# A change to a kernel

A Trainium2 kernel in raw Bass. Each change is traced through the code before it is run; then its result is given, and at the end why.

## The inputs

From the reference program:

~~~python
D_MODEL = 2048
BATCH = 1
SEQ = 256
DEPTH = 1
D_MIX = D_MODEL
SSD_WIDTH = D_MIX // 2
ATT_WIDTH = D_MIX - SSD_WIDTH
SSD_HEAD_DIM = 64
SSD_HEADS = SSD_WIDTH // SSD_HEAD_DIM
SSD_GROUPS = 2
SSD_STATE = 128
SSD_CHUNK = 128
CONV_WIDTH = 4
CONV_CH = SSD_WIDTH + 2 * SSD_GROUPS * SSD_STATE
ATT_HEAD_DIM = 64
ATT_HEADS = ATT_WIDTH // ATT_HEAD_DIM
ATT_KV_HEADS = 4
ATT_GROUP = ATT_HEADS // ATT_KV_HEADS
KV_WIDTH = ATT_KV_HEADS * ATT_HEAD_DIM
CMP_BLOCK = 32
CMP_STRIDE = 16
CMP_HIDDEN = 256
SEL_BLOCK = 64
N_SELECT = 16
WINDOW = 512
Q_BLOCK = 128
N_BRANCH = 3
ROPE_THETA = 500000.0
ROPE_DIM = ATT_HEAD_DIM // 4
D_FF = -((-8 * D_MODEL) // (3 * 256)) * 256
NORM_EPS = 1e-6
NEG_INF = -1e30
FORCE_SCORE = 1e4
IN_WIDTHS = (SSD_WIDTH, CONV_CH, SSD_HEADS, ATT_WIDTH, KV_WIDTH, KV_WIDTH, KV_WIDTH, KV_WIDTH, KV_WIDTH, KV_WIDTH, ATT_HEADS * N_BRANCH)
D_IN = sum(IN_WIDTHS)
A_HEAD_DIM = 128
A_WIDTH = D_MODEL // 2
A_HEADS = A_WIDTH // A_HEAD_DIM
A_CHUNK = 64
def setup_inputs(seed=0):
    out = dict(first_inputs(seed))
    for name, value in second_inputs(seed + 1).items():
        if name != "x":
            out[name + "_2"] = value
    return out
def setup_inputs(seed=0):
    import zlib
    import numpy as np
    out = dict(_drawn_inputs(seed))
    spreads = {}
    factors = {'conv_b': 3.892,
     'cmp_pe_k': 8.0,
     'b_fox_f_2': 6.386,
     'hgrn_norm_w_2': 6.011,
     'norm_mix_post_2': 3.464,
     'norm_ffn_pre_2': 3.327,
     'norm_ffn_post_2': 4.973}
    for name, (base, spread) in spreads.items():
        noise = np.random.default_rng([zlib.crc32(name.encode()), seed]).standard_normal(out[name].shape)
        drawn = base * np.exp(spread * noise) if base else spread * noise
        out[name] = jnp.asarray(drawn.astype(out[name].dtype))
    for name, factor in factors.items():
        out[name] = (out[name] * factor).astype(out[name].dtype)
    return out
~~~

## The kernel

This version passes the check below. Parts that the changes do not touch are left out, as marked.

~~~python
import numpy as np
import concourse.bass as bass
from concourse import mybir
from contextlib import ExitStack
P = 128
D = 2048
T = 256
KT = D // P
CH = 512
FF = 5632
NCH = FF // CH
GROUPS = [(0, 4), (4, 8), (8, 11)]
# ... lines 13 to 16 left out
LEVELS = [64, 32, 16, 8, 4, 2, 1]
# ... lines 18 to 29 left out
class Engine:
    def __init__(self, sem):
        self.sem, self.n, self.queue, self.seen = sem, 0, [], {}
    def do(self, fn, inc=True):
# ... lines 34 to 36 left out
    def wait(self, *marks):
        for m in marks:
            if m is not None and self.seen.get(m[0].name, 0) < m[1]:
                self.seen[m[0].name] = m[1]
                self.queue.append((m, None))
    def last(self):
        return (self.sem, self.n) if self.n else None
    def play(self, eng):
        for fn, inc in self.queue:
            if inc is None:
                eng.wait_ge(fn[0], fn[1])
            else:
                ins = fn(eng)
                if inc:
                    ins.then_inc(self.sem, 1)
def build(nc, ins, out, tap=None):
    F = mybir.dt.float32
# ... lines 54 to 58 left out
    MUL, ADD, SUB, MAX, MIN = ALU.mult, ALU.add, ALU.subtract, ALU.max, ALU.min
    ctx = ExitStack()
    with ctx:
        def sb(name, shape, dt=F):
            return ctx.enter_context(nc.sbuf_tensor(name, shape, dt))
        def sem(name):
            return ctx.enter_context(nc.semaphore(name))
        raw = sb("raw", [P, NRAW, 1024])
        whi = sb("whi", [P, NSPL, 1024], R)
        wlo = sb("wlo", [P, NSPL, 1024], R)
        xhi = sb("xhi", [P, KT, T], R)
        xlo = sb("xlo", [P, KT, T], R)
        h = sb("h", [P, 2, D])
        scr = sb("scr", [P, 2, D])
# ... lines 73 to 78 stand in the diff
        hhi = sb("hhi", [P, KT, T], R)
        hlo = sb("hlo", [P, KT, T], R)
        ps = ctx.enter_context(nc.psum_tensor("ps", [P, 8, 512], F))
        def C(name, rows=P):
            o, w = OFF[name]
            return cst[0:rows, o:o + w]
        V = Engine(sem("s_dve"))
        A = Engine(sem("s_act"))
        E = Engine(sem("s_pe"))
        S = Engine(sem("s_sp"))
# ... lines 89 to 95 left out
        def W_(o, *shape):
            n = int(np.prod(shape))
            ap = W[:, o:o + n]
            if len(shape) == 2:
                return ap.rearrange("p (a b) -> p a b", a=shape[0])
            if len(shape) == 3:
                return ap.rearrange("p (a b c) -> p a b c", a=shape[0], b=shape[1])
            if len(shape) == 4:
                return ap.rearrange("p (a b c d) -> p a b c d", a=shape[0], b=shape[1], c=shape[2])
            return ap
# ... lines 106 to 116 left out
        def act(o, i, f=ACT.Copy, w=(), own=True, **kw):
            A.wait(*w)
            if own:
                A.wait(A.last())
            return A.do(lambda e: e.activation(o, i, f, **kw))
        def tt(o, a, b, op, w=(), own=True):
            V.wait(*w)
            if own:
                V.wait(V.last())
            return V.do(lambda e: e.tensor_tensor(o, a, b, op))
        def ts(o, a, s1, s2, op0, op1=None, w=()):
            V.wait(*w, V.last())
            if op1 is None:
                return V.do(lambda e: e.tensor_scalar(o, a, s1, None, op0))
            return V.do(lambda e: e.tensor_scalar(o, a, s1, s2, op0, op1))
# ... lines 132 to 137 left out
        def vcopy(o, a, w=()):
            V.wait(*w, V.last())
            return V.do(lambda e: e.tensor_copy(o, a))
        def mm(o, l, r, start=True, stop=True, inc=False, w=(), skip=False):
            E.wait(*w)
            return E.do(lambda e: e.matmul(o, l, r, start=start, stop=stop, skip_group_check=skip), inc)
        def tp(o, i, inc=False, w=()):
            E.wait(*w)
            k = i.shape[0]
# ... lines 147 to 168 stand in the diff
            marks = [V.last(), A.last(), E.last()]
            for e in (V, A, E):
                e.wait(*marks)
        items = []
        def item(name, src, kind, ks, ncols, opnd="x", rawonly=False):
            items.append(dict(name=name, src=src, kind=kind, ks=ks, nc=ncols, op=opnd, raw=rawonly))
        def kpairs(a, b):
            return [[k, k + 1] for k in range(a, b, 2)]
        w_in1, w_n1, cmp1, w_outd, gu1, dn1 = (ins[n] for n in ("w_in1", "w_n1", "cmp1", "w_out1", "gu1", "dn1"))
        names = ["k", "q0", "q1", "v", "c", "x0", "x1", "x2", "z0", "z1"]
        kinds = dict(k="feat", q="feat", v="tok", c="feat", x="feat", z="tok")
# ... lines 180 to 186 stand in the diff
        for c in range(4):
            item(f"1oa{c}", w_outd[c][4:8], "tok", kpairs(0, 8), CH, "h")
        for c in range(4):
            item(f"1os{c}", w_outd[c][0:4], "tok", kpairs(8, 16), CH, "h")
        def ffn_items(b, gu, dn):
            for g, (c0, c1) in enumerate(GROUPS):
                for c in range(c0, c1):
                    item(f"{b}fg{c}", gu[0][c], "tok", kpairs(0, KT), CH)
                    item(f"{b}fu{c}", gu[1][c], "tok", kpairs(0, KT), CH)
                for c in range(4):
                    item(f"{b}fd{g}_{c}", dn[c][2 * c0:2 * c1], "tok", kpairs(0, 4 * (c1 - c0)), CH, "h")
        ffn_items(1, gu1, dn1)
        w_in2 = ins["w_in2"]
        names = (["af0", "af1", "aq0", "aq1", "ai0", "ai1", "ag0", "ag1", "bq0", "bq1", "bk0", "bk1", "bv0", "bv1"]
                 + [f"ga{c}" for c in range(4)] + [f"gb{c}" for c in range(4)])
# ... lines 202 to 208 stand in the diff
            item(f"2ub{c}", ins["w_up"][1][c], "tok", kpairs(8, 16), CH)
        for c in range(4):
            item(f"2o{c}", ins["w_o"][c], "tok", kpairs(0, KT), CH, "h")
        ffn_items(2, ins["gu2"], ins["dn2"])
        units = []
        for it in items:
            it["first"] = len(units)
            for u, ks in enumerate(it["ks"]):
                units.append(dict(item=it, u=u, ks=ks, src=it["src"][u], n=len(ks) * it["nc"]))
        state = dict(dma=0, split=0, nraw={})
        def pump_dma(upto=10 ** 9):
            while state["dma"] < min(len(units), upto):
# ... lines 221 to 228 left out
                S.queue.append((lambda e, u=u, slot=slot: e.dma_start(raw[:, slot, 0:u["n"]], u["src"]).then_inc(s_raw[slot], 16), False))
# ... lines 230 to 232 left out
        def pump_split(upto):
            while state["split"] <= min(upto, len(units) - 1):
# ... lines 235 to 245 left out
                lo = tt(wlo[:, s, 0:n], raw[:, r, 0:n], whi[:, s, 0:n].bitcast(F), SUB, w=(hi, split_free[s]), own=False)
# ... lines 247 to 253 left out
        later = []
        def due(n):
            for t in [t for t in later if t[0] <= n]:
                later.remove(t)
                t[1]()
        pe_units = [0]
        pair_at = [0]
        held = []
        def run_item(it, evac, defer=False):
# ... lines 263 to 265 left out
            hi_t, lo_t = opnds[it["op"]]
            nU = len(it["ks"])
            ncol = it["nc"]
            for ui in range(nU):
# ... lines 270 to 272 left out
                pump_dma()
                if ui == 0:
                    E.wait(*pair_free[pair])
                if it["raw"]:
                    E.wait(u["landed"])
# ... lines 278 to 288 stand in the diff
                    E.wait(u["hi"])
                    s = u["slot"]
                    wh = whi[:, s, 0:u["n"]].rearrange("p (k n) -> p k n", n=ncol)
                    wl = wlo[:, s, 0:u["n"]].rearrange("p (k n) -> p k n", n=ncol)
                    nk = len(u["ks"])
                    for kk, k in enumerate(u["ks"]):
# ... lines 295 to 301 stand in the diff
                                xl_ = lo_t[:, k, tb * 128:tb * 128 + 128]
                                mm(o, xl_, wh[:, kk, :], start=f0, stop=False)
                                mm(o, xh_, wh[:, kk, :], start=False, stop=False)
                                last = mm(o, xh_, wl[:, kk, :], start=False, stop=l0, w=(u["lo"],),
                                          inc=(kk == nk - 1 and tb == 1))
                        else:
                            for ct in range(4):
                                o = banks[ct // 2][:, (ct % 2) * 256:(ct % 2) * 256 + 256]
                                wh_ = wh[:, kk, ct * 128:ct * 128 + 128]
                                wl_ = wl[:, kk, ct * 128:ct * 128 + 128]
                                mm(o, wh_, hi_t[:, k, :], start=(f0 and ct % 2 == 0), stop=False, skip=True)
                                mm(o, wh_, lo_t[:, k, :], start=False, stop=False, skip=True)
                                last = mm(o, wl_, hi_t[:, k, :], start=False, stop=l0, skip=True, w=(u["lo"],),
                                          inc=(kk == nk - 1 and ct == 3))
                    split_free[s] = last
                pe_units[0] += 1
                if ui == nU - 1:
                    if defer:
                        def put_off(pair=pair, banks=banks, last=last):
                            pair_free[pair] = list(evac(it, banks, last))
                        held.append(put_off)
# ... lines 323 to 327 left out
        def run(names, evac, side=None, ratio=1, defer=False):
            for nm in names:
                it = items[item_at[0]]
                item_at[0] += 1
                assert it["name"] == nm, (it["name"], nm)
                for _ in run_item(it, evac, defer):
                    for _ in range(ratio):
                        if side is not None:
                            next(side, None)
# ... lines 337 to 347 left out
        def chain(*gens):
            for g in gens:
                yield from g
        junk = W_(WN - 512, 512)
        ones = C("OS")[:, 0:128]
        class Row:
            def __init__(self, width, chunks):
                self.width, self.parts, self.rs, self.m = width, small(2, chunks), small(2), None
            def add(self, tb, c, src, w):
                self.m = act(junk[:, 0:src.shape[1]], src, ACT.Square, accum_out=self.parts[:, tb, c:c + 1], w=w)
            def finish(self):
                p, r = self.parts, self.rs
# ... lines 360 to 362 left out
                else:
                    m = vcopy(r, p[:, :, 0], w=(m,))
                m = ts(r, r, 1.0 / self.width, EPS, MUL, ADD, w=(m,))
                m = act(r, r, ACT.Sqrt, w=(m,))
                self.m = vdo(lambda e: e.reciprocal(r, r), w=(m,))
# ... lines 368 to 382 stand in the diff
            A.wait(*prior)
            V.wait(*prior)
            if wcols is None:
                pv = pb.rearrange("p (a b) -> p a b", a=2)
                hi = act(hi_t[:, k:k + 2, :], pv, w=(m,), own=False)
                lo = tt(lo_t[:, k:k + 2, :], pv, hi_t[:, k:k + 2, :].bitcast(F), SUB, w=(hi,), own=False)
            else:
                for j in range(2):
                    hi = act(hi_t[:, k + j, :], pb[:, j * 256:j * 256 + 256], w=(m,), scale=wcols(k + j), own=False)
                for j in range(2):
                    lo = stt(lo_t[:, k + j, :], pb[:, j * 256:j * 256 + 256], wcols(k + j), hi_t[:, k + j, :].bitcast(F), MUL, SUB, w=(hi,))
            opnd_ready[dst][k] = opnd_ready[dst][k + 1] = (hi, lo)
            return (hi, lo)
        def tiles_T(dst, k, col, marks, wcols=None, prior=(), src=scr):
            b = B.get()
            pb = B.ap(b)
            for j in range(2):
                for tb in range(2):
                    m = tp(pb[:, j * 256 + tb * 128:j * 256 + tb * 128 + 128], src[:, tb, col + j * 128:col + j * 128 + 128],
                           inc=(j == 1 and tb == 1), w=marks)
            ms = evac_split(dst, k, pb, m, wcols, prior)
            B.put(b, *ms)
            return m
# ... lines 406 to 409 left out
        def load_bcw(i, marks):
            def go():
                S.wait(*marks)
                S.queue.append((lambda e: e.dma_start(bcw, ins["wb"][i]).then_inc(s_bc, 16), False))
# ... lines 414 to 417 left out
        def ffn(b, acc_first, row, done, side=None, before=()):
# ... lines 419 to 432 left out
                def transposes():
                    for j in range(0, 4, 2):
                        fst["h_free"] = tiles_T("h", 4 * (c - g0) + j, j * 128, (ms[-1],), prior=(fst.get("down"),), src=Hb)
                later.append((pe_units[0] + 2, transposes))
                return ms
            def ev_down(it, banks, last):
# ... lines 439 to 442 left out
                for tb in range(2):
# ... lines 444 to 446 left out
                    else:
                        ms.append(tt(o, o, banks[tb], ADD, w=(last, A.last() if g == 1 and not acc_first else None)))
# ... lines 449 to 451 left out
            for g, (c0, c1) in enumerate(GROUPS):
                for c in range(c0, c1):
                    run([f"{b}fg{c}"], ev_gate, side)
                    run([f"{b}fu{c}"], ev_up)
                run([f"{b}fd{g}_{c}" for c in range(4)], ev_down)
        qf = W_(0, 8, T)
        qr = W_(2048, 8, T)
        kr = W_(4096, 4, T)
        vt = W_(5120, 2, CH)
        xT = W_(6144, 12, T)
        sz = W_(9216, 2, 1024)
        kraw = W_(11264, 4, T)
        ckv = W_(12288, 4, T)
        flat = W_(13312, 2, 16, 60)
        hid = W_(15232, 2, 2, 60)
        hrep = W_(15472, 2, 240)
        BD = W_(15952, 2, CH)
        SX = W_(16976, 512)
# ... lines 470 to 475 stand in the diff
        flat_ready = []
        gs = small(2, 48)
        dt = small(2, 16)
        aa = small(2, 16)
        zsum = small(24, 4)
# ... lines 481 to 484 left out
        sp = [small(32) for _ in range(4)]
        ec = small(48)
        R1 = {}
        def ev_feat(dst, row, scale=None):
            def ev(it, banks, last):
                n = int(it["name"][-1]) if it["name"][-1].isdigit() else 0
                ms = []
                for b in range(2):
                    o = dst[:, n * 4 + 2 * b:n * 4 + 2 * b + 2, :]
                    pv = banks[b].rearrange("p (a b) -> p a b", a=2)
                    if scale is None:
                        ms.append(tt(o, pv, RB2, MUL, w=(last, R1["RB"])))
                    else:
                        ms.append(stt(o, pv, scale, RB2, MUL, MUL, w=(last, R1["RB"])))
                R1[it["name"]] = ms[-1]
                return ms
# ... lines 501 to 534 left out
        def attend(tasks):
# ... lines 536 to 538 left out
            for i in range(n + 4):
# ... lines 540 to 544 left out
                if 1 <= i < n + 1:
# ... lines 546 to 556 left out
                    A.wait(V.last(), pm_free[i % 2])
# ... lines 558 to 565 left out
                if 3 <= i < n + 3:
# ... lines 567 to 570 left out
                    E.wait(t["pt"])
# ... lines 572 to 586 left out
        def attention1():
            E.wait(R1["rope"], R1["1v"])
# ... lines 589 to 632 left out
        def compressed():
# ... lines 634 to 657 left out
            for tb in range(2):
# ... lines 659 to 688 left out
                for gp in range(2):
                    mt = tp(pb[0:120, gp * 128:gp * 128 + 128], PMs[0][:, gp * 120:gp * 120 + 120], inc=(gp == 1), w=(m,))
# ... lines 691 to 693 left out
                for gp in range(2):
# ... lines 695 to 699 left out
                    B.put(b, m2)
                    tt(att_o(tb, gp), att_o(tb, gp), rt, ADD, w=(m2,))
                yield
        def flatten():
            pes = [C("pek"), C("pev")]
            for kv in range(2):
                for par in range(2):
                    p0 = par * 64
                    for jp in range(2):
                        for q in range(2):
                            for hq in range(2):
                                src = ckv[p0:p0 + 64, kv * 2 + hq, :].rearrange("p (i j) -> p i j", j=16)
                                c0 = (2 * hq + par) * 15
                                o = flat[jp * 64:jp * 64 + 64, kv, 8 * q:8 * q + 8, c0:c0 + 15]
                                i_ = src[:, q:q + 15, jp:16:2].rearrange("p i j -> p j i")
                                pe = pes[kv][p0:p0 + 64, 16 * q + jp:16 * q + 16:2].unsqueeze(2).to_broadcast([64, 8, 15])
                                m = tt(o, i_, pe, ADD, w=(R1["1c"],), own=False)
                    if kv == 1 and par == 1:
                        flat_ready.append(m)
# ... lines 719 to 731 stand in the diff
                m = act(gs[:, tb, :], banks[tb][:, 16:64], ACT.Sigmoid, w=(last, rowA.m), scale=rowA.rs[:, tb:tb + 1])
                ms.append(stt(dt[:, tb, :], banks[tb][:, 0:16], rowA.rs[:, tb:tb + 1], C("dtb"), MUL, ADD, w=(m,)))
            d32 = dt.rearrange("p a b -> p (a b)")
            m = softplus(d32, d32, 32, w=(V.last(),))
            e = act(ec[:, 0:16], C("alog"), ACT.Exp)
            m = ts(ec[:, 0:16], ec[:, 0:16], -1.0, None, MUL, w=(e,))
            tt(aa, dt, bc(ec[:, 0:16], 1, [P, 2, 16]), MUL, w=(m,))
            R1["1g"] = V.last()
            R1["1ga"] = A.last()
            return ms
        def ev_conv(it, banks, last):
# ... lines 743 to 745 left out
            for b in range(2):
                ms.append(tt(CT[:, 2 * b:2 * b + 2, :], banks[b].rearrange("p (a b) -> p a b", a=2), RB2, MUL,
                             w=(last, R1["RB"], R1.get("tap0"))))
            first = [None] * 4
            def taps(j):
# ... lines 751 to 754 left out
                if j > 0:
                    t = n * 4 + j - 1
                    o = xT[:, t, :]
                    for q in range(1, 4):
                        m = stt(o[:, q:T], CT[:, j - 1, 0:T - q], cw[:, t * 4 + 3 - q:t * 4 + 4 - q], o[:, q:T], MUL, ADD, w=(first[j - 1],))
                    if j == 4:
                        R1["taps", n] = m
            for j in range(5):
                later.append((pe_units[0] + 1 + j, lambda j=j: taps(j)))
            return ms
        def ev_z(it, banks, last):
            n = int(it["name"][-1])
            ms = [act(sz[:, tb, n * 512:n * 512 + 512], banks[tb], ACT.Silu, w=(last, rowA.m), scale=rowA.rs[:, tb:tb + 1]) for tb in range(2)]
# ... lines 768 to 772 left out
        xe = W_(15360, 1024)
        st = W_(16384, 2, 512)
        cbm = W_(17408, 4, 128)
        UA = W_(17920, 2, 4, 128)
        EE = W_(18944, 2, 4, 128)
# ... lines 778 to 796 stand in the diff
                    b = B.get()
                    pb = B.ap(b)
                    for j in range(4):
                        m = tp(pb[:, j * 128:j * 128 + 128], xT[:, 4 * q + j, tb * 128:tb * 128 + 128], inc=(j == 3), w=(R1["1x2"],))
                    a = act(xs[:, tb, q * 512:q * 512 + 512], pb, w=(m,))
                    B.put(b, a)
                yield
            b = B.get()
            pb = B.ap(b)
            for g in range(2):
                m = tp(pb[:, g * 128:g * 128 + 128], xT[:, 8 + g, 0:128], inc=(g == 1))
            mb = act(Bt, pb[:, 0:256], w=(m,))
            B.put(b, mb)
# ... lines 810 to 812 left out
            b = B.get()
            pb = B.ap(b)
            mm(pb[:, 0:16], C("OS")[:, 128:256], aa[:, 0, :], w=(R1["1g"],))
            m = mm(pb[:, 16:32], C("U"), aa[:, 1, :], inc=True)
            m = act(ec[:, 16:48], pb[:, 0:32], ACT.Exp, w=(m,))
            B.put(b, m)
# ... lines 819 to 824 stand in the diff
                m = mm(pb, Bt[:, g * 128:g * 128 + 128], xe[:, g * 512:g * 512 + 512], inc=True, w=(mxe, mb))
                a = act(st[:, g, :], pb, w=(m,))
                B.put(b, a)
            yield
            for g in range(2):
                b = B.get()
                pb = B.ap(b)
                m = mm(pb, xT[:, 10 + g, 128:256], st[:, g, :], inc=True, w=(a,))
                m = tt(ys[:, 1, g * 512:g * 512 + 512].rearrange("p (h d) -> p h d", h=8), pb.rearrange("p (h d) -> p h d", h=8),
                       bc(ec[:, 32 + 8 * g:40 + 8 * g], 2, [P, 8, 64]), MUL, w=(m,))
                B.put(b, m)
            b = B.get()
            pb = B.ap(b)
            for c in range(2):
                for g in range(2):
                    m = mm(pb[:, (2 * c + g) * 128:(2 * c + g) * 128 + 128], xT[:, 8 + g, c * 128:c * 128 + 128],
                           xT[:, 10 + g, c * 128:c * 128 + 128], inc=(c == 1 and g == 1))
            mcb = tt(cbm, pb.rearrange("p (a b) -> p a b", a=4), bc(C("U"), 1, [P, 4, 128]), MUL, w=(m,))
            B.put(b, mcb)
# ... lines 844 to 851 left out
            mu, seg, me, mk, va, obs = {}, {}, {}, {}, {}, {}
            for i in range(-1, n + 4):
# ... lines 854 to 858 left out
                if i >= 3 and i - 3 < n and part[i - 3][2] == 1:
                    g, c, _ = part[i - 3]
# ... lines 861 to 871 left out
                if 0 <= i - 1 < n:
                    g, c, _ = part[i - 1]
                    mk[i - 1] = tt(MM[:, (i - 1) % 2, :, :], EE[:, (i - 1) % 2, :, :], bc(cbm[:, 2 * c + g, :], 1, [P, 4, 128]), MUL,
                                   w=(me[i - 1], va.get(i - 3), mcb))
                if i + 1 < n:
                    g, c, hq = part[i + 1]
                    h0 = 8 * g + 4 * hq
# ... lines 879 to 894 left out
        aq = W_(S0, 8, T)
# ... lines 896 to 900 left out
        DD = W_(S0 + 9728, 4, T)
        QE = W_(S0 + 10752, 4, T)
# ... lines 903 to 906 left out
        def lower_bounds():
            l0, l1 = C("lb0"), C("lb1")
# ... lines 909 to 917 left out
            A.wait(m)
        def ev_af(it, banks, last):
# ... lines 920 to 927 left out
            for t in range(n * 4, n * 4 + 4):
                ts(ak[:, t, :], ak[:, t, :], lbt[:, 1, t:t + 1], None, MUL, w=(mk,))
                act(ab[:, t, :], ab[:, t, :], ACT.Ln, scale=lbt[:, 1, t:t + 1], bias=lbt[:, 0, t:t + 1], w=(mk,))
                V.wait(A.last())
# ... lines 932 to 935 left out
        def ev_t1024(dst, func=ACT.Copy):
            def ev(it, banks, last):
                n = int(it["name"][-1])
                ms = [act(dst[:, tb, n * 512:n * 512 + 512], banks[tb], func, w=(last, R1["rsB"]), scale=rsB[:, tb:tb + 1]) for tb in range(2)]
                R1[it["name"]] = ms[-1]
                return ms
            return ev
        def ev_ga(which):
            def ev(it, banks, last):
                n = int(it["name"][-1])
                ms = []
                for tb in range(2):
                    o = W[:, which * 4096 + n * 1024 + tb * 512:which * 4096 + n * 1024 + tb * 512 + 512]
                    ms.append(act(o, banks[tb], ACT.Sigmoid, w=(last, R1["rsB"], R1["fox"] if which else None), scale=rsB[:, tb:tb + 1]))
                R1[it["name"]] = ms[-1]
                return ms
            return ev
        rsB = small(2)
        gsil = scr[:, :, 1024:2048]
        def hgrn():
            E.wait(R1["2ai1"])
            for hg in range(2):
                h0 = 4 * hg
                vdo(lambda e: e.memset(AM, 0.0), w=(E.last(),))
                if hg == 0:
                    vdo(lambda e: e.memset(QE, 0.0))
                    vdo(lambda e: e.memset(KE, 0.0))
                seq = [0, 128] + LEVELS
                mE = None
                def decay(m_):
                    nb = T // (2 * m_)
                    bv = ab[:, h0:h0 + 4, :].rearrange("p h (n s m) -> p (h n) s m", s=2, m=m_)
                    dv = DD.rearrange("p h (n s m) -> p (h n) s m", s=2, m=m_)
                    anc = bv[:, :, 0, m_ - 1].unsqueeze(2).to_broadcast([P, 4 * nb, m_])
# ... lines 970 to 979 stand in the diff
                    ql, kl = (QE, KE) if m_ else (aq[:, h0:h0 + 4, :], ak[:, h0:h0 + 4, :])
                    if m_ == 128:
                        bs = [B.get()]
                        pb = B.ap(bs[0])
                        for r in range(4):
                            m = mm(pb[:, r * 128:r * 128 + 128], kl[:, r, 0:128], ql[:, r, 128:256], inc=(r == 3), w=(me,))
                    else:
                        bs = [B.get(), B.get()]
                        for c in range(2):
                            pb = B.ap(bs[c])
                            for r in range(4):
                                m = mm(pb[:, r * 128:r * 128 + 128], kl[:, r, c * 128:c * 128 + 128], ql[:, r, c * 128:c * 128 + 128],
                                       inc=(r == 3 and c == 1), w=(me,))
                    if li + 1 < len(seq):
# ... lines 994 to 1000 stand in the diff
                        lix = 0 if m_ == 0 else 1 + LEVELS.index(m_)
                        mask = C("lev")[:, lix * 128:lix * 128 + 128].bitcast(I32)
                        for c in range(2):
                            pb = B.ap(bs[c])
                            B.put(bs[c], vdo(lambda e, c=c, pb=pb, mask=mask: e.copy_predicated(
# ... lines 1006 to 1009 left out
                for c in range(2):
                    b = B.get()
                    bs.append(b)
                    pb = B.ap(b)
                    for r in range(4):
                        hd = h0 + r
                        o = pb[:, r * 128:r * 128 + 128]
                        m = mm(o, AM[:, 4 * c + r, :], ai[:, c, hd * 128:hd * 128 + 128], start=True, stop=(c == 0), w=(ma,),
                               inc=(r == 3 and c == 0))
                        if c == 1:
                            m = mm(o, A2[:, r, :], ai[:, 0, hd * 128:hd * 128 + 128], start=False, stop=True, inc=(r == 3))
                yield
                for c in range(2):
# ... lines 1023 to 1031 left out
                    o = scr[:, c, h0 * 128:h0 * 128 + 512].rearrange("p (h d) -> p h d", h=4)
                    B.put(bs[c], tt(o, pv, bc(t4, 2, [P, 4, 128]), MUL))
# ... lines 1034 to 1044 left out
        def ev_bf(it, banks, last):
            ms = []
            for tb in range(2):
                ms.append(stt(lf[:, tb, :], banks[tb][:, 0:8], rsB[:, tb:tb + 1], C("bfox"), MUL, ADD, w=(last, R1["rsB"])))
            l16 = lf.rearrange("p a b -> p (a b)")
            softplus(l16, l16, 16, w=(ms[-1],), neg=True)
            R1["2bf"] = V.last()
            return ms
# ... lines 1053 to 1058 stand in the diff
            V.wait(A.last())
            tasks = []
            def task(tb, h0, nh, first, lastt):
                Kn, nb = 128 * (tb + 1), tb + 1
                L0 = LU[:, 0, 0:nh, :]
                L1 = LU[:, 1, 0:nh, :]
                def scores(pb):
                    lu = tt(L0, bc(C("U"), 1, [P, nh, 128]), bc(lf[:, tb, h0:h0 + nh], 2, [P, nh, 128]), MUL, w=(E.last(), R1["2bf"]))
                    if tb:
                        lu = tt(L1, bc(ones, 1, [P, nh, 128]), bc(lf[:, 0, h0:h0 + nh], 2, [P, nh, 128]), MUL)
                    for r in range(nh):
                        o = pb[:, r * Kn:r * Kn + Kn]
                        mm(o, bq[:, h0 + r, tb * 128:tb * 128 + 128], bk[:, h0 + r, 0:Kn], start=True, stop=False)
                        if tb:
                            mm(o[:, 0:128], LU[:, 1, r, :], C("OS")[:, 128:256], start=False, stop=False, w=(lu,))
                        m = mm(o, LU[:, 0, r, :], C("OS")[:, 256 - Kn:256], start=False, stop=True, inc=(r == nh - 1), w=(lu,))
                    return m
                def values(po, pt):
                    for r in range(nh):
                        for kb in range(nb):
                            c = ((h0 + r) % 4) * 128
# ... lines 1080 to 1084 left out
                if lastt:
                    n0, hq = len(tasks) + 1 - 4 // nh, h0 // 4
                    def fin(po, pv):
                        w4 = wgt[:, 0:4].rearrange("p (a b) -> p a b", b=nh)
# ... lines 1089 to 1117 left out
            def transposes():
                for j in range(0, 4, 2):
                    tiles_T("h", 4 * n + j, n * 512 + j * 128, (R1[f"mg{n}"],), prior=(R1[f"mg{n}"],))
            later.append((pe_units[0] + 2, transposes))
            return ms
        def ev_acc(dst, add, row=None):
            def ev(it, banks, last):
                n = int(it["name"][-1])
                ms = []
                for tb in range(2):
                    o = dst[:, tb, n * 512:n * 512 + 512]
                    ms.append(tt(o, o, banks[tb], ADD, w=(last,)) if add else act(o, banks[tb], w=(last,)))
                    if row is not None:
                        row.add(tb, n, o, (ms[-1],))
                R1["acc"] = ms[-1]
                if add:
                    V.wait(ms[-1])
                return ms
# ... lines 1136 to 1144 left out
        def chunk_T(n, m, row, wname, src=h, delay=1, prior=None):
            def go():
                for tb in range(2):
                    row.add(tb, n, src[:, tb, n * 512:n * 512 + 512], (m,))
                for j in range(0, 4, 2):
                    tiles_T("x", 4 * n + j, n * 512 + j * 128, (m,), wcols=lambda k: C(wname)[:, k:k + 1] if isinstance(wname, str) else wname[:, k:k + 1],
                            prior=(prior or m,), src=src)
                if n == 3:
                    row.finish()
# ... lines 1154 to 1157 left out
        rowA, rowS, rowF, rowX, rowY, rowP, rowZ = Row(D, 4), Row(1024, 2), Row(D, 4), Row(D, 4), Row(D, 4), Row(D, 4), Row(D, 4)
# ... lines 1159 to 1163 left out
        def load(sem_, o, i):
            n_c[0] += 1
            S.queue.append((lambda e: e.dma_start(o, i).then_inc(sem_, 16), False))
# ... lines 1167 to 1175 left out
        for tb in range(2):
            load(s_x, h[:, tb, :], ins["x"][tb])
        load(s_k, cst[:, NPAR:], ins["cst"][:, NPAR:])
        A.wait((s_c, 16))
        V.wait((s_c, 16))
        def x_tiles(q):
            for k in range(4 * q, 4 * q + 4):
                w = C("anw")[:, k:k + 1]
                hi = act(xhi[:, k, :], xt[:, k, :], w=((s_xt[q], 16),), scale=w, own=False)
                lo = stt(xlo[:, k, :], xt[:, k, :], w, xhi[:, k, :].bitcast(F), MUL, SUB, w=(hi, (s_xt[q], 16)))
                opnd_ready["x"][k] = (hi, lo)
        def start_side():
# ... lines 1188 to 1192 left out
            x_tiles(3)
            for _ in range(6):
                yield
            for tb in range(2):
                for c in range(4):
# ... lines 1198 to 1208 stand in the diff
        next(side)
        run(["1k"], ev_feat(kraw, None), side, defer=True)
        run(["1q0"], ev_feat(qf, None), side)
        for _ in side:
            pass
# ... lines 1214 to 1220 stand in the diff
        run(["1x0"], ev_conv, side)
        run(["1mk", "1mv"], ev_cmp, att)
        def second():
            yield from att
            yield from compressed()
            yield from attention_T()
            yield from ssd()
# ... lines 1228 to 1238 stand in the diff
        def done1(c, m):
            chunk_T(c, m, rowX, fwn)
        A.wait(tt(fwn, C("fnl"), C("nmp"), MUL))
        ffn(1, True, rowF, done1, before=before)
        lower_bounds()
        def x2():
            yield
            V.wait(mb)
            for tb in range(2):
                for c in range(4):
                    o = h[:, tb, c * 512:c * 512 + 512]
                    m = stt(o, o, rowX.rs[:, tb:tb + 1], bcw[:, c * 512:c * 512 + 512], MUL, MUL, w=(rowX.m, E.last()))
                    rowZ.add(tb, c, o, (m,))
                    if c % 2:
                        yield
            m = rowZ.finish()
# ... lines 1255 to 1262 stand in the diff
        keep = nc.dram_tensor("keep", (P, 2 * D), F, kind="Internal").ap()
        ones256 = C("OS")[:, 0:1].to_broadcast([P, T])
        side = x2()
        run(["2af0"], ev_af, side, defer=True)
        run(["2af1"], ev_af, side)
        for _ in side:
            pass
        run(["2aq0", "2aq1"], ev_feat(aq, None))
        run(["2ai0", "2ai1"], ev_t1024(ai))
        V.wait((s_keep, 16))
        side = hgrn()
        run(["2ag0", "2ag1"], ev_t1024(gsil, ACT.Silu), side)
# ... lines 1275 to 1286 stand in the diff
            tiles_T("x", k, k * 128, (R1["oa"],), wcols=lambda kk: C("hnw"), prior=(xdone,))
        for k in range(8, 16, 2):
            R1["o_T"] = tiles_T("x", k, k * 128, (R1["fox"],), prior=(xdone,))
        S.wait(R1["o_T"])
        S.queue.append((lambda e: e.dma_start(h[:, :, :].rearrange("p a b -> p (a b)"), keep).then_inc(s_keep, 16), False))
        mb = load_bcw(1, [V.last(), A.last(), E.last()])
        run([f"2ua{c}" for c in range(4)], ev_ua)
        run([f"2ub{c}" for c in range(4)], ev_ub)
        before = (V.last(), A.last(), E.last())
        def ev_o(it, banks, last):
            c = int(it["name"][-1])
            ms = []
            for tb in range(2):
                rowY.add(tb, c, banks[tb], (last,))
                ms.append(tt(scr[:, tb, c * 512:c * 512 + 512], banks[tb], bcw[:, c * 512:c * 512 + 512], MUL, w=(rowY.m, mb)))
            return ms
        run([f"2o{c}" for c in range(4)], ev_o)
# ... lines 1304 to 1309 left out
        prior = E.last()
# ... lines 1311 to 1322 left out
        side = posts()
        next(side)
        ffn(2, False, rowP, done2, side=side, before=before)
        flush()
        rowG.finish()
        for c in range(4):
            for tb in range(2):
                S.wait(post(c, rowG, tb))
                S.queue.append((lambda e, tb=tb, c=c: e.dma_start(out[tb][:, c * 512:c * 512 + 512], h[:, tb, c * 512:c * 512 + 512]).then_inc(s_out, 16), False))
        S.wait((s_out, 16 * 8))
        assert item_at[0] == len(items) and state["dma"] == len(units)
        with nc.Block() as block:
            @block.sync
            def _(e):
                S.play(e)
            @block.scalar
            def _(e):
                A.play(e)
            @block.vector
            def _(e):
                V.play(e)
            @block.tensor
            def _(e):
                E.play(e)
def constants():
# ... lines 1348 to 1350 left out
    def put(name, a):
        o, w = OFF[name]
        c[:a.shape[0], o - NPAR:o - NPAR + w] = a.reshape(a.shape[0], -1)
# ... lines 1354 to 1399 left out
def kernel(**inputs):
# ... lines 1401 to 1404 left out
    z, xbc, dtr, q, kc, vc, ks, vs, kw, vw, gate = np.split(w, np.cumsum([1024, 1536, 16, 1024] + [256] * 6), axis=1)
# ... lines 1406 to 1409 left out
    aq, af, ai, ag, bq, bk, bv, bf, ga, gb = np.split(w2, np.cumsum([1024] * 7 + [8, 2048]), axis=1)
# ... lines 1411 to 1416 left out
        cols.append(np.concatenate([pe, pe], axis=0))
# ... lines 1418 to 1444 left out
    ins = {k[3:]: nc.dram_tensor(k, v.shape, mybir.dt.float32, kind="ExternalInput").ap() for k, v in arrays.items()}
# ... lines 1446 to 1449 left out
~~~

## The check

Each version is built for the chip and then run in the instruction-level simulator with its race detector on. The run must end, and the outputs must be finite and agree with the reference within bounds. A version can fail by a data race, a semaphore race, a deadlock, NaN or inf, wrong values, a read of memory that it has not written, or a refusal by the build. The simulator fills memory that was never written with NaN and refuses most reads of bytes that still belong to an earlier tile.

## Change 1, to the kernel above

~~~diff
--- before.py
+++ after.py
@@ -73,6 +73,7 @@
         cst = sb("cst", [P, NCST])
         sm = sb("sm", [P, 1280])
         RB = sb("RB", [P, T])
+        thin = sb("thin", [64, T])
         WN = (nc.sbuf_bytes_remaining // 4 - 64) // 2 * 2
         with nc.sbuf_tensor("W", [P, WN], F) as Wt:
             W = Wt
@@ -147,22 +148,15 @@
             return E.do(lambda e: e.transpose(o, i, C("ident")[0:k, 0:k]), inc)
         class Banks:
             def __init__(self):
-                self.free, self.busy, self.at = [[] for _ in range(4)], [False] * 4, 0
+                self.free, self.idle = [[] for _ in range(4)], [0, 1, 2, 3]
             def get(self):
-                for _ in range(4):
-                    i = self.at
-                    self.at = (self.at + 1) % 4
-                    if not self.busy[i]:
-                        break
-                else:
-                    raise AssertionError("no bank")
-                self.busy[i] = True
+                i = self.idle.pop(0)
                 E.wait(*self.free[i])
                 return i
             def ap(self, i):
                 return ps[:, 4 + i, :]
             def put(self, i, *marks):
-                self.busy[i] = False
+                self.idle.append(i)
                 self.free[i] = list(marks)
         B = Banks()
         def fence():
@@ -180,7 +174,7 @@
         for n, nm in enumerate(names):
             item("1" + nm, w_in1[n], kinds[nm[0]], kpairs(0, KT), CH)
             if nm == "v":
-                item("1g", w_n1, "tok", [list(range(KT))], 64)
+                item("1g", w_n1, "thin", [list(range(KT))], 64)
             if nm == "x0":
                 item("1mk", cmp1[0], "cmp", [list(range(4 * u, 4 * u + 4)) for u in range(4)], 256, rawonly=True)
                 item("1mv", cmp1[1], "cmp", [list(range(4 * u, 4 * u + 4)) for u in range(4)], 256, rawonly=True)
@@ -202,7 +196,7 @@
         for n, nm in enumerate(names):
             item("2" + nm, w_in2[n], "feat" if nm[:2] in ("af", "aq", "bq", "bk") else "tok", kpairs(0, KT), CH)
             if nm == "bv1":
-                item("2bf", ins["w_n2"], "tok", [list(range(KT))], 8)
+                item("2bf", ins["w_n2"], "thin", [list(range(KT))], 8)
         for c in range(4):
             item(f"2ua{c}", ins["w_up"][0][c], "tok", kpairs(0, 8), CH)
         for c in range(4):
@@ -278,11 +272,8 @@
                     w4 = raw[:, gi % NRAW, 0:u["n"]].rearrange("p (k n) -> p k n", n=ncol)
                     kv = 0 if it["name"] == "1mk" else 1
                     for kk, k in enumerate(u["ks"]):
-                        for ht in range(2):
-                            last = mm(banks[0][:, ht * 60:ht * 60 + 60], w4[:, kk, ht * 128:ht * 128 + 128],
-                                      flat[:, kv, k, :], start=(k == 0 and ht == 0), stop=(k == 15),
-                                      inc=(kk == len(u["ks"]) - 1 and ht == 1), skip=True,
-                                      w=flat_ready if kk == 0 else ())
+                        last = mm(banks[0][0:60, 0:256], flat[:, kv, k, :], w4[:, kk, :], start=(k == 0), stop=(k == 15),
+                                  inc=(kk == len(u["ks"]) - 1), w=flat_ready if kk == 0 else ())
                     u["freed"] = (last,)
                     pump_dma()
                 else:
@@ -295,7 +286,12 @@
                         E.wait(*(opnd_ready[it["op"]][k] or ()))
                         f0 = ui == 0 and kk == 0
                         l0 = ui == nU - 1 and kk == nk - 1
-                        if it["kind"] == "tok":
+                        if it["kind"] == "thin":
+                            o = banks[0][0:ncol, 0:T]
+                            mm(o, wh[:, kk, :], hi_t[:, k, :], start=f0, stop=False)
+                            mm(o, wh[:, kk, :], lo_t[:, k, :], start=False, stop=False)
+                            last = mm(o, wl[:, kk, :], hi_t[:, k, :], start=False, stop=l0, inc=(kk == nk - 1), w=(u["lo"],))
+                        elif it["kind"] == "tok":
                             for tb in range(2):
                                 o = banks[tb][:, 0:ncol]
                                 xh_ = hi_t[:, k, tb * 128:tb * 128 + 128]
@@ -368,15 +364,16 @@
                 return self.m
         RB2 = RB[:, :].unsqueeze(1).to_broadcast([P, 2, T])
         def spread(rs, w):
+            for tb in range(2):
+                m = ts(rsq[:, tb, :], ones, rs[:, tb:tb + 1], None, MUL, w=w)
+            yield
             b = B.get()
             pb = B.ap(b)
             for tb in range(2):
-                m = ts(rsq[:, tb, :], ones, rs[:, tb:tb + 1], None, MUL, w=w)
-            for tb in range(2):
                 m = mm(pb[:, tb * 128:tb * 128 + 128], rsq[:, tb, :], C("ident"), inc=(tb == 1), w=(m,))
-            m = vcopy(RB[:, :], pb[:, 0:256], w=(m,))
-            B.put(b, m)
-            return m
+            R1["RB"] = vcopy(RB[:, :], pb[:, 0:256], w=(m,))
+            B.put(b, R1["RB"])
+            held.pop()()
         rsq = small(2, 128)
         def evac_split(dst, k, pb, m, wcols, prior):
             hi_t, lo_t = opnds[dst]
@@ -470,6 +467,7 @@
         PMs = [W_(17488, 512), W_(18000, 512)]
         PTs = [W_(18512, 512), W_(19024, 512)]
         RT = W_(20048, 512)
+        hidT = W_(19536, 2, 256)
         CT = W_(20560, 4, T)
         kcT = W_(21584, 60)
         assert 21644 <= WN - 512, WN
@@ -719,13 +717,33 @@
                     yield
         def ev_cmp(it, banks, last):
             kv = 0 if it["name"] == "1mk" else 1
-            m = act(hid[:, kv, :, :], banks[0][:, 0:120].rearrange("p (a b) -> p a b", a=2), ACT.Silu, w=(last,))
-            R1[it["name"]] = m
+            m = act(hidT[0:60, kv, :], banks[0][0:60, 0:256], ACT.Silu, w=(last,))
+            def transposes():
+                b = B.get()
+                pb = B.ap(b)
+                for ht in range(2):
+                    mt = tp(pb[:, ht * 60:ht * 60 + 60], hidT[0:60, kv, ht * 128:ht * 128 + 128], inc=(ht == 1), w=(m,))
+                R1[it["name"]] = a = act(hid[:, kv, :, :], pb[:, 0:120].rearrange("p (a b) -> p a b", a=2), w=(mt,))
+                B.put(b, a)
+            later.append((pe_units[0] + 2, transposes))
             return [m]
         def ev_v(it, banks, last):
             ms = [act(vt[:, tb, :], banks[tb], w=(last, rowA.m), scale=rowA.rs[:, tb:tb + 1]) for tb in range(2)]
             R1[it["name"]] = ms[-1]
             return ms
+        def ev_thin(then):
+            def ev(it, banks, last):
+                n = it["nc"]
+                m = act(thin[0:n, :], banks[0][0:n, 0:T], w=(last,))
+                def go():
+                    b = B.get()
+                    pb = B.ap(b)
+                    for tb in range(2):
+                        mt = tp(pb[:, tb * 64:tb * 64 + n], thin[0:n, tb * 128:tb * 128 + 128], inc=(tb == 1), w=(m,))
+                    B.put(b, *then(it, [pb[:, 0:64], pb[:, 64:128]], mt))
+                later.append((pe_units[0] + 2, go))
+                return [m]
+            return ev
         def ev_g1(it, banks, last):
             ms = []
             for tb in range(2):
@@ -778,19 +796,20 @@
         MM = W_(19968, 2, 4, 128)
         Bt = W_(20992, 256)
         def attention_T():
-            yield
-            marks = (V.last(),)
+            R1["attended"] = marks = (V.last(), A.last(), E.last())
+            yield
             for k in range(0, 8, 2):
-                tiles_T("h", k, 1024 + k * 128, marks, prior=marks + (E.last(), A.last()))
+                tiles_T("h", k, 1024 + k * 128, marks, prior=marks)
                 yield
         def ssd():
             while ("taps", 2) not in R1:
                 yield
-            V.wait(E.last(), A.last())
-            A.wait(E.last(), V.last())
+            V.wait(*R1["attended"])
+            A.wait(*R1["attended"])
             for t in range(0, 12, 4):
                 m = act(xT[:, t:t + 4, :], xT[:, t:t + 4, :], ACT.Silu, w=(R1["taps", 2],), own=False)
             R1["1x2"] = m
+            yield
             yield
             for tb in range(2):
                 for q in range(2):
@@ -819,6 +838,7 @@
             yield
             mxe = tt(xe.rearrange("p (h d) -> p h d", h=16), xd[:, 0, :].rearrange("p (h d) -> p h d", h=16),
                      bc(ec[:, 16:32], 2, [P, 16, 64]), MUL, w=(m, mx))
+            yield
             for g in range(2):
                 b = B.get()
                 pb = B.ap(b)
@@ -970,10 +990,10 @@
                     tt(dv[:, :, 1, :], bv[:, :, 1, :], anc, SUB, w=(R1["2af1"], R1["2aq1"]))
                     md = tt(dv[:, :, 0, :], anc, bv[:, :, 0, :], SUB, own=False)
                     return act(DD, DD, ACT.Exp, w=(md,))
-                def factors(m_):
+                def factors(m_, mp):
                     def v(ap):
                         return ap.rearrange("p h (n s m) -> p (h n) s m", s=2, m=m_)
-                    tt(v(QE)[:, :, 1, :], v(aq[:, h0:h0 + 4, :])[:, :, 1, :], v(DD)[:, :, 1, :], MUL, w=(mE, E.last()))
+                    tt(v(QE)[:, :, 1, :], v(aq[:, h0:h0 + 4, :])[:, :, 1, :], v(DD)[:, :, 1, :], MUL, w=(mE, mp))
                     return tt(v(KE)[:, :, 0, :], v(ak[:, h0:h0 + 4, :])[:, :, 0, :], v(DD)[:, :, 0, :], MUL, own=False)
                 me = R1["2aq1"]
                 for li, m_ in enumerate(seq):
@@ -994,7 +1014,7 @@
                         mE = decay(seq[li + 1])
                     yield
                     if li + 1 < len(seq):
-                        me = factors(seq[li + 1])
+                        me = factors(seq[li + 1], m)
                     if m_ == 128:
                         B.put(bs[0], vcopy(A2, B.ap(bs[0]).rearrange("p (a b) -> p a b", a=4), w=(m,)))
                     else:
@@ -1053,6 +1073,8 @@
         foxw = [W_(S0 + 9216 + 512 * i, 512) for i in range(5)]
         def fox():
             nonlocal SXt, PMs, PTs
+            while "2bf" not in R1:
+                yield
             SXt, PMs, PTs = foxw[0], foxw[1:3], foxw[3:5]
             E.wait(R1["2bv1"], R1["2bk1"])
             A.wait(R1["oa"])
@@ -1198,11 +1220,11 @@
                     rowA.add(tb, c, h[:, tb, c * 512:c * 512 + 512], ((s_x, 32),))
                 yield
             rowA.finish()
+            yield
             E.wait((s_k, 16))
             V.wait((s_k, 16))
             A.wait((s_k, 16))
-            R1["RB"] = spread(rowA.rs, (rowA.m,))
-            held.pop()()
+            yield from spread(rowA.rs, (rowA.m,))
             yield
         x_tiles(0)
         side = start_side()
@@ -1214,7 +1236,7 @@
         assert not held
         run(["1q1"], ev_feat(qf, None), rope(kraw, kr, 4, (R1["1k"],)))
         run(["1v"], ev_v, rope(qf, qr, 8, (R1["1q1"],)))
-        run(["1g"], ev_g1)
+        run(["1g"], ev_thin(ev_g1))
         att = attention1()
         run(["1c"], ev_feat(ckv, None), att)
         side = both(att, flatten())
@@ -1228,11 +1250,12 @@
         side = second()
         run(["1x1", "1x2"], ev_conv, side)
         run(["1z0", "1z1"], ev_z, side)
+        n = 0
         while opnd_ready["h"][7] is None:
-            next(side)
+            next(side); n += 1
+        print("left", n)
         run([f"1oa{c}" for c in range(4)], ev_acc(h, True), side)
-        for _ in side:
-            pass
+        print("left", sum(1 for _ in side))
         before = (V.last(), A.last(), E.last())
         run([f"1os{c}" for c in range(4)], ev_os)
         mb = load_bcw(0, before)
@@ -1255,8 +1278,7 @@
             R1["rsB"] = tt(rsB, rowZ.rs, rowX.rs, MUL)
             while not held:
                 yield
-            R1["RB"] = spread(rsB, (R1["rsB"],))
-            held.pop()()
+            yield from spread(rsB, (R1["rsB"],))
             yield
             S.wait(m)
             S.queue.append((lambda e: e.dma_start(keep, h[:, :, :].rearrange("p a b -> p (a b)")).then_inc(s_keep, 16), False))
@@ -1275,12 +1297,11 @@
         run(["2bq0", "2bq1"], ev_feat(bq, None, 128.0 ** -0.5), side)
         run(["2bk0", "2bk1"], ev_feat(bk, None), side)
         run(["2bv0", "2bv1"], ev_t1024(bv_), side)
-        run(["2bf"], ev_bf, side)
+        run(["2bf"], ev_thin(ev_bf), side)
         side = chain(side, fox())
         run([f"2ga{c}" for c in range(4)], ev_ga(0), side)
         run([f"2gb{c}" for c in range(4)], ev_ga(1), side)
-        for _ in side:
-            pass
+        print("left", sum(1 for _ in side))
         xdone = E.last()
         m = V.last()
         for k in range(0, 8, 2):
~~~

### Trace

1. Hunks in order.
   - `thin` [64, T] is added, so W loses about 1 KiB per partition.
   - `Banks` becomes a FIFO over PSUM banks 4 to 7.
   - `1g` and `2bf` become kind "thin".
   - The raw compression matmul swaps operands and writes `banks[0][0:60, 0:256]`.
   - The thin branch writes `banks[0][0:ncol, 0:256]`.
   - `spread` becomes a generator that sets `R1["RB"]` and pops `held`.
   - `hidT` takes W 19536..20048.
   - `ev_cmp` defers two transposes.
   - `ev_thin` copies to `thin`, transposes into one bank of `B`, then calls `ev_g1` or `ev_bf`.
   - `attention_T` and `ssd` use `R1["attended"]`, and `ssd` gains yields.
   - `factors` waits on `mp`.
   - `fox` spins on `2bf`.
   - Start and x2 use `yield from spread`, and drains print counts.

2. Space. WN is derived from what remains. The sizes of `raw`, `whi` and `cst` depend on lines left out, so no total can be formed. Growth is 1 KiB.

3. Banks. `get` pops the oldest idle index and puts its `free` marks on E. `put` appends. Trips: get 0, get 1, put 0, get 2, get 3, get 0 with 0's marks. Every mark belongs to an instruction already queued, so FIFO order adds no cycle. An empty list would raise at build. `hgrn` holds at most two banks at its yield between levels, and a deferred `go` needs one. How many `attend` holds is in lines left out.

4. Compression. `flat[:, kv, k, :]` is [128, 60] stationary and `w4[:, kk, :]` is [128, 256] moving, so the output is [60, 256], 1 KiB of one bank. k runs 0..15 over four units, with `start` at k=0 and `stop` at k=15. `hidT[0:60, kv, :]` is written by ScalarE under `w=(last,)`. Transposes read `hidT[0:60, kv, ht*128...]` after m and give [128, 60] at columns 0 and 60, which matches `hid`'s (ht, 60) layout. Does `hidT` overlap a live tile? PTs end at 19536 and RT begins at 20048. EE (18944..19968) and MM (19968..20992) overlap it, but they belong to `ssd`, after `attended`. This closes for the printed names.

5. Thin matmul. `wh[:, kk, :]` is [128, 64] or [128, 8] and `hi_t[:, k, :]` is [128, 256]. The three products hi·hi, hi·lo and lo·hi accumulate with `start=f0` at k=0 and `stop=l0` at k=15. The increment is on the last matmul. `thin[0:n, :]` is written after `last`, and only rows 0..n-1 are read. `transpose` takes k = n from `i.shape[0]`, so the identity is n by n. Is `thin` overwritten by 2bf while 1g's transposes read it? ScalarE waits on `mt` inside `ev_g1` long before, so that is ordered.

6. The consumers after the transpose. `go` calls `then(it, [pb[:, 0:64], pb[:, 64:128]], mt)`. Both pieces lie in one 2 KiB bank: bytes 0..255 and 256..511 of every partition. Before the change, `banks[0]` and `banks[1]` were a pair, used by the tok branch as separate 512-column outputs. `ev_g1` now runs as follows.
   - tb=0: ScalarE `act(gs[:, 0, :], banks[0][:, 16:64], ... w=(last, rowA.m))` reads pb[:, 16:64]. VectorE `stt(dt[:, 0, :], banks[0][:, 0:16], ..., w=(m,))` waits for that act and reads pb[:, 0:16].
   - tb=1: ScalarE reads pb[:, 80:128]. Its waits are `last` (the mt already met), `rowA.m` and `A.last()`, which is the tb=0 act. None names VectorE's tb=0 `stt`.

   Does anything order ScalarE's second read against VectorE's first? Both are released by the same event, the first act's completion, on different queues. `rowA.m` is far older, and nothing sits between the two acts on ScalarE. Nothing orders them, and they read the same bank on all four quadrants. The Trainium skill's PSUM page says ScalarE-read with VectorE-read on one bank and quadrant collides even at disjoint columns, and gives wrong data. The code elsewhere respects this: in `ev_o`, `tt` waits on `rowY.m`, though it uses nothing that Square computes; both read `banks[tb]`. The suspicion stands.

7. `ev_bf` in the same wrapper. Its reads of pb[:, 0:8] and pb[:, 64:72] are both `stt` on VectorE, and `B.put` holds those marks. No second engine reads the bank.

8. `spread`. `ts` writes `rsq` on VectorE and m is the second one. After the yield E waits m and writes two 128-column pieces; `vcopy` waits for the matmul. On the second use, the earlier `vcopy` had already made VectorE wait for E's reads of `rsq`. `ones` needs `s_k`; `V.wait((s_k, 16))` precedes `yield from`. `held` must be filled by 1k's last unit, and six yields plus the sum-of-squares yields precede the pop. Two added yields only delay it, and 1q0 offers eight more units. The exact count rests on lines left out.

9. `factors`. `mp` is m from this level's last matmul, incremented at r=3. For li=0 it reads `aq` and `ak`; for later levels QE and KE. The Trainium skill's tensor-engine page says matmuls complete in program order, so m covers all earlier QE/KE reads, including those of hg=0. The KE product follows behind the same wait in VectorE's queue. Closed.

10. `attended`. The three marks are taken when `attention_T` starts, after `compressed` has issued. `ssd` writes over attention buffers after both V and A wait for them. CT, written later by `ev_conv`, overlaps Bt at 20992..21248. ScalarE's Silu waits for `R1["taps", 2]`, whose stt is the last CT read, so Bt's later write is ordered.

11. `fox`. `R1["2bf"]` is set by `go` two units into 2ga, so the spin ends before the final drain. For 1g, `go` fires in 1c. Where attention first needs `gs` is in lines left out.

12. Weighing. The deferred compression, `factors`, `spread` and `attended` close on printed waits. The unordered ScalarE and VectorE reads of one PSUM bank in `ev_g1` do not close, and the dependency graph leaves them open on every schedule. The expected first failure is a PSUM bank conflict reported as a data race. The remaining doubt is whether the detector counts two reads.

Verdict before the run: it fails with a data race (chance of passing: 24 in 100).

### Result

The version failed with a data race.

~~~text
PsumBankConflict: PSUM bank conflict (core 0): DVE READ(ps) and the earlier Activation READ(ps) both use PSUM bank 4, partitions 0-31, and nothing orders them: the earlier instruction is Activation instruction #68 and engine DVE is only synchronized with Activation instructions through #67.
Prior Instruction I-2901 : ACT Activation wait:S[s_act]>=67 out=[dt.float32@sm_set+304:[[1280, 128], [1, 48]]] in=[dt.float32@ps_set+2128:[[4096, 128], [1, 48]], 0, dt.float32@sm_set+883:[[1280, 128], [1, 1]], 0] func=ActivationFunctionType.Sigmoid  update:S[s_act]++1
Current Instruction I-6558 : DVE TensorScalarPtr wait:S[s_dve]>=84 out=[dt.float32@sm_set+352:[[1280, 128], [1, 16]]] in=[dt.float32@ps_set+2048:[[4096, 128], [1, 16]], dt.float32@sm_set+882:[[1280, 128], [1, 1]], dt.float32@cst_set+213:[[3169, 128], [1, 16]]] op0=AluOpType.mult reverse0=False op1=AluOpType.add reverse1=False apply_transpose=False is_tensor_scalar_addr=False is_scalar_tensor_tensor=True is_tensor_tensor_scan=False negate_second_output=False  update:S[s_dve]++1
~~~

## Trying a fix

Step 6 found it. Activation #68 reads from ps_set+2128, 80 columns into bank 4 (tb=1). DVE's read at ps_set+2048 is the tb=0 `stt`, synchronized only through #67. The second `act` must wait for that `stt`; later bank reads then form a chain.

~~~diff
--- before.py
+++ after.py
@@ -748,5 +748,5 @@
             ms = []
             for tb in range(2):
-                m = act(gs[:, tb, :], banks[tb][:, 16:64], ACT.Sigmoid, w=(last, rowA.m), scale=rowA.rs[:, tb:tb + 1])
+                m = act(gs[:, tb, :], banks[tb][:, 16:64], ACT.Sigmoid, w=(last, rowA.m, *ms), scale=rowA.rs[:, tb:tb + 1])
                 ms.append(stt(dt[:, tb, :], banks[tb][:, 0:16], rowA.rs[:, tb:tb + 1], C("dtb"), MUL, ADD, w=(m,)))
             d32 = dt.rearrange("p a b -> p (a b)")
~~~

At tb=0 `ms` is empty. At tb=1 it holds the first `stt`, so the four reads of the bank alternate between the engines, each waiting for the one before. That `stt` is already queued and depends only on earlier marks, so no cycle appears, and no space is used. The risk is a second fault behind this one, in the looser `attended` or `factors` waits or over buffers placed in left-out lines. Chance of passing: 77 in 100.

The patched version passed the check.

The run confirms that adding `*ms` clears the race and that no second fault shows in this check; the patched version was not run on a chip. The patch cures the fault and keeps the whole change, giving up only the overlap of the tb=0 `stt` with the tb=1 `act`. The cause says the second `act` "must wait for that `stt`"; the opposite order, both `act`s before either `stt`, also separates them.

## Why change 1 failed

By the Trainium skill's PSUM page, two engines on one bank and quadrant must be ordered, reads included. ScalarE-read with VectorE-read raises `PSUM_COLLISION` on trn2 and mostly returns wrong data, so overlapping reads would matter on a chip too. Before the change `banks` were a pair's two separate banks, so one trip's `stt` and the next trip's `act` never shared one.

The trace in hindsight. Step 6 decided it, with the right pair and the right missing wait. The doubt in step 12, whether the detector counts two reads, is settled: it does. Step 3 on `attend`, step 8 on the yield count and step 11 on the first use of `gs` rested on left-out lines; the patched version, which differs from the failing one only in `ev_g1`, shows that none of them fails this check.

To carry over. When a change moves operands from separate PSUM banks into slices of one bank, recheck every consumer loop in which ScalarE and VectorE both read or write those slices on the same quadrants: a wait from one engine to the other in each trip does not by itself order the next trip's access.
